# A change to a kernel

A Trainium2 kernel in Tile. Each change is traced through the code before it is run; then its result is given, and at the end why.

## The inputs

From the reference program:

~~~python
D_MODEL = 2048
BATCH = 1
SEQ = 512
DEPTH = 1
CHUNK = 64
LEFT_CHUNKS = 8
BAND = LEFT_CHUNKS + 1
D_MIX = D_MODEL
D_ATTN = D_MIX // 2
D_CONV = D_MIX - D_ATTN
HEAD_DIM = 64
N_HEADS = D_ATTN // HEAD_DIM
REL_CLIP = 256
N_REL = 2 * REL_CLIP + 1
CONV_WIDTH = 3
D_IN_PROJ = 3 * D_ATTN + 3 * D_CONV
N_GROUPS = 4
EXPERTS_PER_GROUP = 8
N_EXPERTS = N_GROUPS * EXPERTS_PER_GROUP
TOP_K_INNER = 2
D_EXPERT = 512
MOE_BLOCK = 128
EPS = 1e-6
NEG_INF = -1e30
kernel_name = "hymba_chunk_attn_shortconv_hiermoe"
_drawn_inputs = setup_inputs
def setup_inputs(seed: int = 0) -> dict:
    key = jax.random.key(seed)
    ks = jax.random.split(key, 18)
    f32 = jnp.float32
    nrm = lambda k, shape, sc: (jax.random.normal(k, shape, f32) * sc).astype(f32)
    return {
        "x": nrm(ks[0], (BATCH, SEQ, D_MODEL), 1.0),
        "norm1": 1.0 + nrm(ks[1], (DEPTH, D_MODEL), 0.02),
        "w_in": nrm(ks[2], (DEPTH, D_MODEL, D_IN_PROJ), D_MODEL ** -0.5),
        "rel_bias": nrm(ks[3], (DEPTH, N_HEADS, N_REL), 0.1),
        "conv_w": nrm(ks[4], (DEPTH, CONV_WIDTH, D_CONV), CONV_WIDTH ** -0.5),
        "g_out_attn": 1.0 + nrm(ks[5], (DEPTH, D_ATTN), 0.02),
        "g_out_conv": 1.0 + nrm(ks[6], (DEPTH, D_CONV), 0.02),
        "w_out": nrm(ks[7], (DEPTH, D_MIX, D_MODEL), D_MIX ** -0.5),
        "norm2": 1.0 + nrm(ks[8], (DEPTH, D_MODEL), 0.02),
        "w_router_group": nrm(ks[9], (DEPTH, D_MODEL, N_GROUPS), D_MODEL ** -0.5),
        "b_router_group": nrm(ks[10], (DEPTH, N_GROUPS), 0.01),
        "w_router_expert": nrm(ks[11], (DEPTH, D_MODEL, N_EXPERTS), D_MODEL ** -0.5),
        "b_router_expert": nrm(ks[12], (DEPTH, N_EXPERTS), 0.01),
        "w_gate": nrm(ks[13], (DEPTH, N_EXPERTS, D_MODEL, D_EXPERT), D_MODEL ** -0.5),
        "w_up": nrm(ks[14], (DEPTH, N_EXPERTS, D_MODEL, D_EXPERT), D_MODEL ** -0.5),
        "w_down": nrm(ks[15], (DEPTH, N_EXPERTS, D_EXPERT, D_MODEL), D_EXPERT ** -0.5),
        "norm_final": 1.0 + nrm(ks[16], (D_MODEL,), 0.02),
    }
def setup_inputs(seed=0):
    import zlib
    import numpy as np
    out = dict(_drawn_inputs(seed))
    spreads = {}
    factors = {'g_out_attn': 2.93,
     'g_out_conv': 3.88,
     'norm2': 2.875,
     'b_router_group': 6.654,
     'b_router_expert': 7.548,
     'norm_final': 2.907}
    for name, (base, spread) in spreads.items():
        noise = np.random.default_rng([zlib.crc32(name.encode()), seed]).standard_normal(out[name].shape)
        drawn = base * np.exp(spread * noise) if base else spread * noise
        out[name] = __import__('jax').numpy.asarray(drawn.astype(out[name].dtype))
    for name, factor in factors.items():
        out[name] = (out[name] * factor).astype(out[name].dtype)
    return out
~~~

## The kernel

This version passes the check below. Parts that the changes do not touch are left out, as marked.

~~~python
from contextlib import ExitStack
import numpy as np
import concourse.bass as bass
import concourse.tile as tile
from concourse import mybir
from concourse._compat import with_exitstack
from concourse.masks import make_identity
F32 = mybir.dt.float32
F32R = mybir.dt.float32r
BF = mybir.dt.bfloat16
I32 = mybir.dt.int32
AF = mybir.ActivationFunctionType
ALU = mybir.AluOpType
AX = mybir.AxisListType
PSUM = bass.MemoryType.PSUM
P = 128
S = 512
D = 2048
KT = D // P
NT = S // P
H = 16
DH = 64
NE = 32
NG = 4
# ... lines 25 to 38 stand in the diff
    _OFF[_k] = (_n, _n + _w)
    _n += _w
NSM = _n
@with_exitstack
def tile_hymba_moe_layer(ctx, tc, xr, xT, smalls, wr, b3, wv, wt, wo, wgu, wd, out):
    nc = tc.nc
    def pool(stack, name, bufs=1, space=None, side="left"):
        kw = dict(name=name, bufs=bufs, reuse_waits="tile", side=side)
        if space is not None:
            kw["space"] = space
        return stack.enter_context(tc.tile_pool(**kw))
    cs = pool(ctx, "cs")
    sm = cs.tile([P, NSM], F32, name="sm")
    def smc(k):
        a, b = _OFF[k]
        return sm[:, a:b]
    ident = cs.tile([P, P], F32, name="ident")
# ... lines 56 to 64 left out
    rs2 = cs.tile([P, NT], F32, name="rs2")
    def rsqrt(dst, src, scale, w):
        nc.vector.tensor_scalar(dst, src, scale, EPS, ALU.mult, ALU.add)
        nc.gpsimd.tensor_tensor(dst, dst, mhalf[:, 0:w], ALU.pow)
    p3p = pool(ctx, "p3p")
# ... lines 70 to 110 left out
    nc.vector.tensor_scalar(esel, smc("eidx"), smc("ecol"), None, ALU.is_equal)
# ... lines 112 to 118 left out
    for _ in range(3):
# ... lines 120 to 129 left out
    def load_first():
        raw = wrp.tile([P, 4, S], F32, name="raw", tag="raw", bufs=2)
        ws = []
        for k, n in ((0, 1), (1, 1), (2, 2)):
            nc.sync.dma_start(xTr[:, k:k + n, :], xT[:, k:k + n, :])
            nc.sync.dma_start(raw[:, k:k + n, :], wv[0, 0, :, k:k + n, :])
            if k % 2 == 0:
                ws.append([whp.tile([P, 2, S], F32R, name=m, tag=m, bufs=3) for m in ("whi", "wlo")])
# ... lines 138 to 157 left out
        for _ in range(min(n, len(fill))):
# ... lines 159 to 161 left out
    def proj_v(b):
        ps = [pp.tile([P, S], F32, name="pp", tag="pp") for _ in range(NT)]
        for c in range(4):
# ... lines 165 to 171 left out
            for hf in range(2):
                w = ws[hf] if first else split_w(raw[:, 2 * hf:2 * hf + 2, :], [P, 2, S])
                for j in range(2):
                    kt = 4 * c + 2 * hf + j
# ... lines 176 to 183 left out
    def proj_t(hb, nfill=None):
        ps = [pp.tile([P, S], F32, name="pp", tag="pp") for _ in range(2)]
        raws = [load_w(wt[hb, c], [P, 8, 256]) for c in range(2)]
        ws = [split_w(raws[0][:, 0:4, :], [P, 4, 256])]
        for s4 in range(4):
# ... lines 189 to 192 left out
            for j in range(4):
                kt = 4 * s4 + j
# ... lines 195 to 243 left out
    def attention(g, L1, R1, R2):
        seq = []
        for c in range(2):
# ... lines 247 to 252 left out
            for i in range(NT):
                for par in range(2):
                    box = []
# ... lines 256 to 266 left out
    for g in range(4):
        L1, R1, R2 = [], [], []
        ps = proj_t(g, FR)
# ... lines 270 to 279 left out
        ps = proj_t(4 + g, FR)
        drain_fill()
        for c in range(2):
            tmp = ap.tile([P, S], F32, name="tmp", tag="tmp", bufs=2)
            nc.vector.tensor_tensor(tmp, ps[c], rstdB, ALU.mult)
            for par in range(2):
                lo, hi = 64 * par, 64 * par + 64
                r1 = ap.tile([P, S], F32R, name="R1", tag="R1", bufs=4)
                r2 = ap.tile([P, S], F32R, name="R2", tag="R2", bufs=4)
# ... lines 289 to 303 left out
    for hb in range(4):
        us, ys = [], []
        ps = proj_t(8 + hb, FR)
# ... lines 307 to 310 left out
        ps = proj_t(12 + hb, FR)
# ... lines 312 to 323 left out
        ps = proj_t(16 + hb)
        if hb == 3:
# ... lines 326 to 328 left out
            mixAs = ExitStack()
            map_ = pool(mixAs, "map", side="right")
            mC, mA = [None] * 4, [None] * 4
# ... lines 332 to 349 left out
    X = xp.tile([P, NT, D], F32, name="X")
    bt = pool(ctx, "bt")
# ... lines 352 to 358 left out
    psR = pool(psB, "psR", bufs=1, space=PSUM, side="right")
# ... lines 360 to 363 left out
        sps = psR.tile([P, 2 * NT], F32, name="tr", tag="tr")
# ... lines 365 to 373 left out
    eye2 = bt.tile([P, 64], F32, name="eye2")
    nc.vector.tensor_tensor(eye2, ident[:, 0:64], ident[:, 64:P], ALU.add)
    def out_half(db, k, m, tail=None):
        ps = [psP.tile([P, S], F32, name="po", tag="po") for _ in range(NT)]
        raws = [load_w(wo[db, 2 * k + c], [P, 4, S]) for c in range(2)]
        ws = [split_w(raws[0][:, 0:2, :], [P, 2, S])]
        def prods(t, ct):
            for n, (a, bb) in enumerate(PASS):
                nc.tensor.matmul(ps[t], m[ct // 2][a][:, ct % 2, P * t:P * t + P], ws[ct // 2][bb][:, ct % 2, :],
                                 start=ct == 0 and n == 0, stop=ct == 7 and n == 2)
        def add(t):
            xs = X[:, t, S * db:S * db + S]
            nc.vector.scalar_tensor_tensor(xs, ps[t], sac[:, 4 * k + t:4 * k + t + 1], xs, ALU.mult, ALU.add)
        for s2 in range(4):
            if s2 < 3:
                o = 2 * ((s2 + 1) % 2)
                ws.append(split_w(raws[(s2 + 1) // 2][:, o:o + 2, :], [P, 2, S]))
            if tail is None or s2 < 2:
                for ct in (2 * s2, 2 * s2 + 1):
                    for t in range(NT):
                        prods(t, ct)
            if db == 0 and k == 0 and s2 == 0:
                norms()
                load_b()
        for t in range(NT):
            if tail is not None:
                prods(t, 4)
                prods(t, 5)
                tail(t, 0)
                prods(t, 6)
# ... lines 404 to 428 stand in the diff
        chunks.setdefault(e, []).extend(load_e(wgu[e, c] if c < 8 else wd[e, c - 8]) for c in cs)
# ... lines 430 to 442 stand in the diff
                tr = psR.tile([P, S], F32, name="tr", tag="tr")
                for t in range(NT):
                    nc.tensor.transpose(tr[:, P * t:P * t + P], X[:, t, P * (kt + q):P * (kt + q) + P], ident)
                xt2.append(bt.tile([P, S], F32, name="x1T", tag="x1T", bufs=2))
                nc.scalar.copy(xt2[q], tr)
# ... lines 448 to 459 stand in the diff
    lps = psR.tile([P, NT, 64], F32, name="lps", tag="tr")
    lg = rp.tile([P, NT, 36], F32, name="lg")
    OHk = [rp.tile([P, NT, NE], BF, name=f"o{k}") for k in range(2)]
    mm = [rp.tile([P, NT], F32, name=f"m{k}") for k in range(3)]
    OH = rp.tile([P, NT, NE], BF, name="OH")
# ... lines 465 to 470 stand in the diff
        for q in range(4):
            nc.tensor.transpose(tr[:, q, :], X[:, t, P * (12 + q):P * (13 + q)], ident)
        xts[t] = bt.tile([P, 4, P], F32, name="x1T", tag="x1T", bufs=2)
        nc.vector.tensor_copy(xts[t][:, 0:2, :], tr[:, 0:2, :])
        nc.scalar.copy(xts[t][:, 2:4, :], tr[:, 2:4, :])
    def first_max(m, src, n):
        o = rp.tile([P, n], F32, name="o", tag=f"o{n}", bufs=2)
        v = rp.tile([P, 1], F32, name="v", tag="v", bufs=4)
        nc.vector.tensor_reduce(m, src, AX.X, ALU.max)
        nc.vector.scalar_tensor_tensor(o, src, m, smc("desc")[:, NE - n:NE], ALU.is_equal, ALU.mult)
        nc.vector.tensor_reduce(v, o, AX.X, ALU.max)
        return o, v
    def route(t):
# ... lines 484 to 487 left out
        nc.vector.scalar_tensor_tensor(l, lps[:, t, 0:36], rs2[:, t:t + 1], smc("rb"), ALU.mult, ALU.add)
        o, v = first_max(mm[0][:, t:t + 1], l[:, 0:4], 4)
        nc.vector.tensor_scalar(o, o, v, OUT, ALU.is_lt, ALU.mult)
        em = rp.tile([P, 2, NE], F32, name="em", tag="em", bufs=2)
        nc.vector.tensor_tensor(em[:, 0, :].rearrange("p (g e) -> p g e", g=4),
                                l[:, 4:36].rearrange("p (g e) -> p g e", g=4),
                                o.unsqueeze(2).to_broadcast([P, 4, 8]), ALU.add)
        o1, o2 = OHk[0][:, t, :], OHk[1][:, t, :]
        o, v = first_max(mm[1][:, t:t + 1], em[:, 0, :], NE)
        nc.vector.tensor_scalar(o1, o, v, None, ALU.is_equal)
        nc.vector.scalar_tensor_tensor(em[:, 1, :], o1, OUT, em[:, 0, :], ALU.mult, ALU.add)
        o, v = first_max(mm[2][:, t:t + 1], em[:, 1, :], NE)
        nc.vector.tensor_scalar(o2, o, v, None, ALU.is_equal)
        nc.vector.tensor_tensor(OH[:, t, :], o1, o2, ALU.add)
# ... lines 502 to 504 left out
    with tc.manual_schedule(engines={mybir.EngineType.PE}):
        out_half(3, 1, mC, tail)
        x1_rows(NT - 1)
        route(NT - 1)
    mixCs.close()
    dense.close()
    er1 = pool(ctx, "er1", side="right")
    er2 = pool(ctx, "er2", side="right")
    ylp = pool(ctx, "ylp")
    wk = pool(ctx, "wk")
    prefetch(1, 4, 5)
    for c, pl, tag, n in ((6, ylp, "Yl", 1), (7, wk, "xg", 2)):
        w = pl.tile([P, D], F32, name="w", tag=tag, bufs=n)
# ... lines 518 to 524 stand in the diff
    psX = pool(ctx, "psX", space=PSUM)
    def rt(shape, name, dt=F32, keep=False):
        return (wk if keep else rtp).tile(shape, dt, name=name)
    iota1 = smc("iota1")
    g2b = smc("g2")
    def select(blocks, col):
        n = sum(w for w, _, _ in blocks)
        Sm = wk.tile([P, NT, n], F32, name="Sm", tag="Sm", bufs=2)
        for w, o, c in blocks:
            nc.vector.tensor_tensor(Sm[:, :, o:o + w], iota1[:, 0:w].unsqueeze(1).to_broadcast([P, NT, w]),
                                    col(c).to_broadcast([P, NT, w]), ALU.is_equal)
        return Sm
    rkp = psL.tile([P, NT, NE], F32, name="rkp", tag="lg")
    RW = rt([P, NT, 2, NE], "RW", keep=True)
    RK, wtok = RW[:, :, 0, :], RW[:, :, 1, :]
    Sm = wk.tile([P, NT, 2 * SLOT], F32, name="Sm", tag="Sm", bufs=2)
    xg = wk.tile([P, KT, 2 * SLOT], F32, name="xg", tag="xg", bufs=2)
    def first_gather(pss, k0, t):
        for i, ps in enumerate(pss):
            for q in range(4):
                kt = k0 + 4 * i + q
                nc.tensor.matmul(ps[:, q, :], X[:, t, P * kt:P * kt + P], Sm[:, t, :],
                                 start=t == 0 and q == 0, stop=t == NT - 1 and q == 3)
            if t == NT - 1:
                kt = k0 + 4 * i
                nc.vector.tensor_tensor(xg[:, kt:kt + 4, :], ps,
                                        g2b[:, kt:kt + 4].unsqueeze(2).to_broadcast([P, 4, P]), ALU.mult)
    with tc.manual_schedule(engines={mybir.EngineType.PE}):
        xps = [psX.tile([P, 4, P], F32, name="xps", tag="gx", bufs=3) for _ in range(2)]
        def rank(t):
# ... lines 555 to 557 left out
            nc.vector.scalar_tensor_tensor(RK[:, t, :], rkp[:, t, :], 1.0, OH[:, t, :], ALU.add, ALU.mult)
            return nc.vector.tensor_tensor(Sm[:, t, :].rearrange("p (e s) -> p e s", e=2),
                                    iota1.unsqueeze(1).to_broadcast([P, 2, SLOT]),
                                    RK[:, t, 0:2].unsqueeze(2).to_broadcast([P, 2, SLOT]), ALU.is_equal)
        rank(0)
        rank(1)
        first_gather(xps, 0, 0)
        rank(2)
        first_gather(xps, 0, 1)
        first_gather(xps[0:1], 0, 2)
# ... lines 568 to 587 stand in the diff
            todo.pop(0)()
    def gate_up(xg, blocks, ch, fill, pre=None):
        pss = [psX.tile([P, S], F32, name="gu", tag="gx", bufs=3) for _ in blocks]
        for c in range(8):
            w = ch[c].rearrange("p (j g f) -> p j g f", j=2, g=2)
            if pre is not None:
                pre(c)
            for (n, o, _), ps in zip(blocks, pss):
                for j in range(2):
                    for g in range(2):
                        r = 64 * g if n == SLOT else 64 * j + 32 * g
                        q = 2 * c + j if n == SLOT else c
                        nc.tensor.matmul(ps[r:r + n, :], xg[:, 2 * c + j, o:o + n], w[:, j, g, :],
                                         start=q == 0, stop=q == (KT - 1 if n == SLOT else 7))
            run(fill if isinstance(fill, int) else fill[c])
        return pss
    def act1(n, ps, rcol):
        sg = bt.tile([n, S], F32, name="sg", tag="junk", bufs=1)
        if n == SLOT:
            a = bt.tile([SLOT, S], F32, name="a", tag="r1", bufs=1)
            nc.scalar.activation(sg, ps[0:64, :], AF.Silu, scale=rcol[0:64])
            nc.vector.scalar_tensor_tensor(a, ps[64:128, :], rcol[64:128], sg, ALU.mult, ALU.mult)
            return a
        g2 = bt.tile([SLOT, S], F32, name="g2t", tag="x1T", bufs=2)
        a = g2[0:32, :]
        nc.scalar.copy(g2, ps[64:128, :])
        nc.vector.tensor_tensor(sg, ps[0:32, :], g2[0:32, :], ALU.add)
        nc.scalar.activation(sg, sg, AF.Silu, scale=rcol[0:32])
        nc.vector.tensor_tensor(a, ps[32:64, :], g2[32:64, :], ALU.add)
        nc.vector.scalar_tensor_tensor(a, a, rcol[0:32], sg, ALU.mult, ALU.mult)
        return a
    def act2(n, a):
        tp = psM.tile([P, 4, n], F32, name="mp", tag="cb", bufs=3)
        for f in range(4):
            nc.tensor.transpose(tp[:, f, :], a[:, P * f:P * f + P], ident[0:n, 0:n])
        aT = wk.tile([P, 4, n], F32, name="aT", tag="aT", bufs=2)
        nc.scalar.copy(aT, tp)
        return aT
    def down(parts, ch, Yh, Yl, mid):
        ws = [ch[8 + db].rearrange("p (f c) -> p f c", f=4) for db in range(4)]
        def block(n, r0, aT, wc, db):
            k = P // n
            ps = psX.tile([P, 256], F32, name="dn", tag="dn", bufs=2)
# ... lines 631 to 635 left out
            for q in range(k):
                c0 = 512 * db + 256 * q
                src, wq = ps[n * q:n * q + n, :], wc[n * q:n * q + n]
                nc.scalar.activation(Yh[r0:r0 + n, c0:c0 + 256], src, AF.Copy, scale=wq)
                nc.vector.scalar_tensor_tensor(Yl[r0:r0 + n, c0:c0 + 256], src, wq,
                                               Yh[r0:r0 + n, c0:c0 + 256].bitcast(F32), ALU.mult, ALU.subtract)
        for db in range(4):
            if db == 2:
                run(mid)
            for p in parts:
                if p[0] == SLOT or db % 2:
                    block(*p, db if p[0] == SLOT else db - 1)
    def slot_t(Sm, w):
        tp = psM.tile([w, S], F32, name="mp", tag="cb", bufs=3)
        for t in range(NT):
            nc.tensor.transpose(tp[:, P * t:P * t + P], Sm[:, t, :], ident)
# ... lines 652 to 673 stand in the diff
    xe = rt([P, NE], "xe", keep=True)
    xtot = rt([P, 1], "xtot", keep=True)
    ctl = rt([1, NE + 1], "ctl", I32, keep=True)
# ... lines 677 to 685 stand in the diff
        for t in range(NT):
            nc.tensor.matmul(cntp, onesb, OH[:, t, :], start=t == 0, stop=t == NT - 1)
        cnt, key, cmp = (rt([P, NE], n) for n in ("cnt", "key", "cmp"))
        keyc, rankc = rt([P, 1], "keyc"), rt([P, 1], "rankc")
        cntc = rt([P, 1], "cntc")
        nc.vector.tensor_copy(cnt, cntp)
        nc.vector.scalar_tensor_tensor(key, cnt, 32.0, smc("rev"), ALU.mult, ALU.add)
        nc.vector.tensor_tensor(cmp, key, esel, ALU.mult)
# ... lines 694 to 700 stand in the diff
        nc.vector.tensor_reduce(cntc, cnt, AX.X, ALU.add)
        return cntc
    def by_tokens():
        tp = psR.tile([64, S], F32, name="rwt", tag="tr")
        for t in range(NT):
            nc.tensor.transpose(tp[:, P * t:P * t + P], RW[:, t, :, :].rearrange("p k e -> p (k e)"), ident)
        T = rt([64, S], "RWT")
        nc.scalar.copy(T, tp)
        return T
    def by_place(cntc, T):
        pl = psL.tile([P, NT + 1, 2, NE], F32, name="pl", tag="lg")
# ... lines 712 to 718 stand in the diff
        nc.vector.tensor_copy(npos, pl[:, NT, 1, :])
    def weights():
        gs = rt([P, NT], "gs")
        gd = rt([P, NT, 4], "gd")
        w1 = rt([P, NT], "w1")
        w2 = rt([P, NT], "w2")
        nc.vector.tensor_tensor(gd, lg[:, :, 0:4], mm[0].unsqueeze(2).to_broadcast([P, NT, 4]), ALU.subtract)
        nc.scalar.activation(gd, gd, AF.Exp)
        nc.vector.tensor_reduce(gs, gd, AX.X, ALU.add)
        nc.vector.tensor_tensor(w2, mm[2], mm[1], ALU.subtract)
        nc.scalar.activation(w2, w2, AF.Exp)
        nc.vector.scalar_tensor_tensor(w1, w2, 1.0, gs, ALU.add, ALU.mult)
        nc.vector.reciprocal(w1, w1)
# ... lines 732 to 762 stand in the diff
    def first(c):
        if c in (2, 4):
            ps = psX.tile([P, 4, P], F32, name="xps", tag="gx", bufs=3)
            for t in range(NT):
                first_gather([ps], 4 * c // 2 + 4, t)
        if c == 1:
            box["cntc"] = counts()
            box["rhs"] = weights()
        if c == 3:
            box["T"] = by_tokens()
        if c == 4:
            by_place(box["cntc"], box["T"])
        if c == 5:
            box["WT"] = slots(box["rhs"])
        if c == 7:
            slots_by_place(box["WT"])
    with tc.manual_schedule(engines={mybir.EngineType.PE}), tc.issue_after(sel_end.ins):
        ps_first, = gate_up(xg, [(SLOT, 0, 0)], chunks[0], 0, first)
    rstack.close()
    psB.close()
    psM = pool(ctx, "psM", space=PSUM, side="right")
    yhp = pool(ctx, "yhp")
    def sq3(ap2, a):
        return ap2.rearrange("p (a b) -> p a b", a=a)
    def pick(dst, m, row, sc, a):
        nc.vector.tensor_tensor(sc, m, row.unsqueeze(1).to_broadcast([P, a, NE]), ALU.mult)
        nc.vector.tensor_reduce(dst, sc, AX.X, ALU.add)
    def order():
        for k in range(4):
            nc.vector.tensor_copy(W32[32 * k:32 * k + 32, 0:NE - LIGHT], WRv[0:32, 0, LIGHT:NE])
        for j, h in enumerate(HEAVY):
# ... lines 794 to 799 stand in the diff
                                smc("thr").unsqueeze(1).to_broadcast([P, NE, 8]), ALU.is_gt)
# ... lines 801 to 808 stand in the diff
        rm = bt.tile([P, NT, 2, SLOT], F32, name="rm", tag="r1", bufs=1)
# ... lines 810 to 816 stand in the diff
    def ytile():
        Yh = yhp.tile([P, D], F32R, name="Yh", tag="Yh", bufs=1)
        Yl = ylp.tile([P, D], F32R, name="Yl", tag="Yl", bufs=1)
        return Yh, Yl
    def overflow_tables():
        nonlocal ovt
        ovt = bt.tile([P, 4, NT * NOV], F32, name="ovt", tag="ovt", bufs=1)
        RKo, Wo = (sq3(ovt[:, k, :], NT) for k in range(2))
        ta = yhp.tile([P, D], F32, name="ta", tag="Yh", bufs=1)
        tb = ylp.tile([P, D], F32, name="tb", tag="Yl", bufs=1)
        cmp = sq3(ta[:, 0:1024], NE)
        EO, df = sq3(ta[:, 1024:1536], NOV), sq3(ta[:, 1536:2048], NOV)
        ge, mo = sq3(tb[:, 0:512], NOV), sq3(tb[:, 512:1024], NOV)
        st, ob, eo = tb[:, 1024:1056], tb[:, 1056:1072], tb[:, 1072:1088]
        nc.vector.tensor_tensor(cmp, eidx.unsqueeze(1).to_broadcast([P, NE, NE]),
                                eidx.unsqueeze(2).to_broadcast([P, NE, NE]), ALU.is_lt)
        pick(st, cmp, xe, cmp, NE)
        oi = eidx[:, 0:NOV].unsqueeze(2).to_broadcast([P, NOV, NE])
        nc.vector.tensor_tensor(df, oi, st.unsqueeze(1).to_broadcast([P, NOV, NE]), ALU.subtract)
        nc.vector.tensor_tensor(EO, df, xe.unsqueeze(1).to_broadcast([P, NOV, NE]), ALU.is_lt)
        nc.vector.tensor_scalar(ge, df, 0.0, None, ALU.is_ge)
        nc.vector.tensor_tensor(EO, EO, ge, ALU.mult)
        nc.vector.scalar_tensor_tensor(df, df, float(SLOT), cap.unsqueeze(1).to_broadcast([P, NOV, NE]),
                                       ALU.mult, ALU.add)
        nc.vector.tensor_tensor(df, df, EO, ALU.mult)
        nc.vector.tensor_reduce(ob, df, AX.X, ALU.add)
        pick(eo, EO, perm, df, NOV)
        nc.vector.tensor_copy(ovi, eo[0:1, :])
        for t in range(NT):
            pick(RKo[:, t, :], EO, RWv[:, t, 0, :], mo, NOV)
            nc.vector.tensor_tensor(RKo[:, t, :], RKo[:, t, :], ob, ALU.subtract)
            pick(Wo[:, t, :], EO, RWv[:, t, 1, :], mo, NOV)
# ... lines 849 to 870 stand in the diff
            nc.vector.tensor_copy(arr[:, :, 0:NOV - 1], tmp[:, :, 0:NOV - 1])
        tmpi = wk.tile([1, NOV], I32, name="shi", tag="shi", bufs=1)
        nc.vector.tensor_copy(tmpi[:, 0:NOV - 1], ovi[:, 1:NOV])
        nc.vector.tensor_copy(ovi[:, 0:NOV - 1], tmpi[:, 0:NOV - 1])
    def overflow():
        nblk = nc.values_load(ctl[0:1, NE:NE + 1], min_val=0, max_val=NOV - 1,
                              skip_runtime_bounds_check_because="1024 picks fill at most 15 further blocks of 64")
        with tc.If(nblk > 0):
            overflow_tables()
            with tc.For_i(0, nblk):
                overflow_block()
            for t in range(NT):
                for db in range(4):
                    sumsq_f(t, db)
    def full(c, o):
        return c, [(SLOT, o, c)]
    def half(c, o):
        return c, [(32, o, c)]
    mids = [i for i in range(2, LIGHT) if i not in HEAVY]
# ... lines 890 to 896 stand in the diff
        return [[0, 1], [2, 3]] if len(unit) == 4 else [[i] for i in range(len(unit))]
    loads = [(u[i][0], c) for u in units for g in groups(u) for cs in (range(8), range(8, 12)) for i in g for c in cs]
    loads = loads[:6] + loads[8:]
    regs = {}
    used = [0]
    def pump(n):
# ... lines 903 to 909 stand in the diff
                e = slice(pos, pos + 1)
            else:
                if pos not in regs:
                    regs[pos] = nc.sync.value_load(ctl[0:1, pos:pos + 1], min_val=0, max_val=NE - 1)
                e = bass.ds(regs[pos], 1)
            src = wgu[e, c] if c < 8 else wd[e, c - 8]
            chunks.setdefault(pos, []).append(load_e(src.rearrange("o p f -> (o p) f")))
    nfb = None
    ssf = rt([P, NT, 4], "ssf", keep=True)
    rsf = rt([P, NT], "rsf", keep=True)
    prev = []
    def sumsq_f(t, db, src=None):
        jnk = bt.tile([P, S], F32, name="jnk", tag="junk", bufs=1)
        nc.scalar.activation(jnk, ACC[:, t, S * db:S * db + S] if src is None else src, AF.Square, accum_out=ssf[:, t, db:db + 1])
    def rcol(c):
        return WRv[:, 1, c:c + 1]
    def wcol(n, c):
        return WRv[:, 0, c:c + 1] if n == SLOT else W32[:, c - LIGHT:c - LIGHT + 1]
    def rkcol(c):
# ... lines 929 to 937 stand in the diff
        Sm, xg, gu_ = cur
        cur = None
# ... lines 940 to 958 stand in the diff
            acts = []
            for i in turn:
                e, blocks = units[p][i]
                if p == 0 and i == 0:
                    pss = [ps_first]
                    order()
                    cur = rows(1)
                else:
                    pss = gate_up(xg, blocks, chunks[e], plan[i][0], pre)
                pump(8 if p or i else 6)
                acts.append([act1(n, ps, rcol(c)) for (n, _, c), ps in zip(blocks, pss)])
            for i, act in zip(turn, acts):
# ... lines 971 to 985 stand in the diff
        run(len(todo))
# ... lines 987 to 993 stand in the diff
                for r in (0, SLOT):
                    nc.tensor.matmul(tp[r:r + SLOT, P * t:P * t + P], Sm[:, t, SLOT * i:SLOT * i + SLOT], ident,
                                     start=True, stop=True)
            ST = bt.tile([P, S], F32R, name="ST", tag="x1T", bufs=2)
            nc.vector.tensor_copy(ST, tp)
            return ST
        def down1(db, aT, wc, ch, Y):
            w = ch[8 + db].rearrange("p (f c) -> p f c", f=4)
            ps = psX.tile([P, 256], F32, name="dn", tag="dn", bufs=2)
# ... lines 1003 to 1006 left out
            for hh in range(2):
                sl = slice(512 * db + 256 * hh, 512 * db + 256 * hh + 256)
                src, wh = ps[64 * hh:64 * hh + 64, :], wc[64 * hh:64 * hh + 64]
                nc.scalar.activation(Y[0:64, sl], src, AF.Copy, scale=wh)
                nc.vector.scalar_tensor_tensor(Y[64:128, sl], src, wh, Y[0:64, sl].bitcast(F32),
                                               ALU.mult, ALU.subtract)
        def comb1(ST, Y, t, db):
            sl = slice(S * db, S * db + S)
            cb = psM.tile([P, S], F32, name="cb", tag="cb", bufs=3)
            nc.tensor.matmul(cb, ST[:, P * t:P * t + P], Y[:, sl], start=True, stop=True)
            nc.vector.tensor_tensor(ACC[:, t, sl], ACC[:, t, sl], cb, ALU.add)
        def gain(q):
            tp = psM.tile([P, S], F32, name="mp", tag="cb", bufs=3)
            for k in range(4):
                nc.tensor.transpose(tp[:, P * k:P * k + P], smc("nf")[:, 4 * q + k:4 * q + k + 1].to_broadcast([P, P]),
                                    ident)
# ... lines 1023 to 1028 left out
        for i, (c, blocks) in enumerate(units[p]):
# ... lines 1030 to 1036 left out
            if i == 0:
                ST = slot_t2(i)
# ... lines 1039 to 1048 left out
        ST = STs[0]
        for db in range(4):
# ... lines 1051 to 1055 left out
        for t, ps in enumerate(ends):
# ... lines 1057 to 1062 left out
    cur = (Sm, xg, [])
    for p in range(len(units)):
        if cur is None:
            cur = rows(p)
        if p == len(units) - 1:
            nfb = wk.tile([P, D], F32, name="nfb", tag="xg", bufs=2)
        with tc.manual_schedule(engines={mybir.EngineType.PE}):
            step(p) if p < len(units) - 1 else last_step(p)
    overflow()
    for t in range(NT):
        nc.vector.tensor_reduce(rsf[:, t:t + 1], ssf[:, t, :], AX.X, ALU.add)
        rsqrt(rsf[:, t:t + 1], rsf[:, t:t + 1], 1.0 / D, 1)
        for db in range(4):
            sl = slice(S * db, S * db + S)
            nc.vector.scalar_tensor_tensor(ACC[:, t, sl], ACC[:, t, sl], rsf[:, t:t + 1],
                                           nfb[:, sl], ALU.mult, ALU.mult)
            nc.sync.dma_start(out[:, t, sl], ACC[:, t, sl])
def _layout(inputs):
    f = np.float32
    g = {k: np.asarray(v) for k, v in inputs.items()}
    x = g["x"][0]
    A = {}
    A["xr"] = x.reshape(NT, P, D).transpose(1, 0, 2)
    A["xT"] = x.T.reshape(KT, P, S).transpose(1, 0, 2)
    def col(v):
        return v.reshape(-1, P).T
    rb = np.concatenate([g["b_router_group"][0], g["b_router_expert"][0]])
    cst = {
        "g1": col(g["norm1"][0]),
        "gout": np.concatenate([col(g["g_out_attn"][0]), col(g["g_out_conv"][0])], axis=1),
        "g2": col(g["norm2"][0]),
        "nf": col(g["norm_final"]),
        "cw": g["conv_w"][0].reshape(3, 8, P).transpose(2, 1, 0).reshape(P, 24),
        "rb": np.broadcast_to(rb, (P, 36)),
# ... lines 1097 to 1102 stand in the diff
                                        np.where(np.arange(32) >= LIGHT, 32, 64)).astype(f), (P, 32)),
        "thr": np.broadcast_to(np.arange(0, 512, 64, dtype=f), (P, 8)),
    }
    A["smalls"] = np.concatenate([cst[k] for k, _ in _COLS], axis=1)
    wr = np.concatenate([g["w_router_group"][0], g["w_router_expert"][0], np.zeros((D, 28), f)], axis=1)
    A["wr"] = wr.reshape(KT, P, 64).transpose(1, 0, 2)
    dist = 384 + np.arange(P)[:, None] - np.arange(S)[None, :]
    idx = np.clip(dist, -256, 256) + 256
    idx = np.where((np.arange(P)[:, None] < 64) & (np.arange(S)[None, :] >= 448), 513, idx)
    rel = np.concatenate([g["rel_bias"][0], np.full((H, 1), NEG, f)], axis=1)
    A["b3"] = rel[:, idx].reshape(8, 2, P, S).transpose(0, 2, 1, 3)
    w = g["w_in"][0]
    A["wv"] = w[:, 2048:3072].reshape(4, 4, P, 2, S).transpose(3, 0, 2, 1, 4)
    wt = np.concatenate([w[:, 0:1024], w[:, 1024:2048], w[:, 5120:6144], w[:, 4096:5120], w[:, 3072:4096]], axis=1)
    A["wt"] = wt.reshape(2, 8, P, 20, 256).transpose(3, 0, 2, 1, 4)
    A["wo"] = g["w_out"][0].reshape(4, 4, P, 4, S).transpose(3, 0, 2, 1, 4)
    gu = np.stack([g["w_gate"][0], g["w_up"][0]], axis=2)
    A["wgu"] = gu.reshape(NE, 8, 2, P, 2, 512).transpose(0, 1, 3, 2, 4, 5).reshape(NE, 8, P, 2048)
    A["wd"] = g["w_down"][0].reshape(NE, 4, P, 4, S).transpose(0, 3, 2, 1, 4).reshape(NE, 4, P, D)
    return {k: np.ascontiguousarray(v, dtype=v.dtype) for k, v in A.items()}
_INS = ["xr", "xT", "smalls", "wr", "b3", "wv", "wt", "wo", "wgu", "wd"]
def kernel(**inputs):
# ... lines 1125 to 1130 left out
    for name in _INS:
        a = A[name]
        arrays[f"in_{name}_dram"] = a
        args.append(nc.dram_tensor(f"in_{name}_dram", a.shape, mybir.dt.from_np(a.dtype), kind="ExternalInput").ap())
    args.append(nc.dram_tensor("out_0_dram", (P, NT, D), F32, kind="ExternalOutput").ap())
# ... lines 1136 to 1140 left out
~~~

## The check

Each version is built for the chip and then run in the instruction-level simulator with its race detector on. The run must end, and the outputs must be finite and agree with the reference within bounds. A version can fail by a data race, a semaphore race, a deadlock, NaN or inf, wrong values, a read of memory that it has not written, or a refusal by the build. The simulator fills memory that was never written with NaN and refuses most reads of bytes that still belong to an earlier tile. Tile gives a tile its slot at its first write; tiles of one tag take their slots in the order in which the code first writes them, while other ready work may be reordered; a deadlock over slots is found when the kernel is built.

## Change 1, to the kernel above

~~~diff
--- before.py
+++ after.py
@@ -25,14 +25,14 @@
 EG = 8
 SLOT = 64
 NOV = 16
-RING = 11
+RING = 14
 HEAVY = (2, 3)
 LIGHT = 22
 EPS = 1e-6
 NEG = -1e30
 OUT = -1e30
 _COLS = [("g1", 16), ("gout", 16), ("g2", 16), ("nf", 16), ("cw", 24), ("rb", 36),
-         ("iota1", 64), ("desc", 32), ("ecol", 1), ("eidx", 32), ("thr", 8), ("rev", 32), ("cap", 32)]
+         ("iota1", 64), ("desc", 32), ("ecol", 1), ("tok", 4), ("eidx", 32), ("thr", 8), ("rev", 32), ("cap", 32)]
 _OFF = {}
 _n = 0
 for _k, _w in _COLS:
@@ -404,25 +404,21 @@
                 prods(t, 7)
                 tail(t, 1)
             add(t)
-    er1 = er2 = ACC = None
+    er1 = er2 = R2 = None
     nload = [0]
     chunks = {}
     def load_e(src):
         n = nload[0]
         nload[0] += 1
-        if n < 25:
-            k = n % 15
-        else:
-            k = (n - 25) % RING
-            k = 10 + k if k < 5 else k - 5
+        k = n % RING
         if k < 6:
             t = P3[:, 2048 * k:2048 * k + 2048]
         elif k < 10:
-            t = ACC[:, k - 6, :]
+            t = R2[:, k - 6, :]
         elif k < 12:
             t = er1.tile([P, 2048], F32, name="ew1", tag="ew1", bufs=2)
         else:
-            t = er2.tile([P, 2048], F32, name="ew2", tag="ew2", bufs=3)
+            t = er2.tile([P, 2048], F32, name="ew2", tag="ew2", bufs=2)
         nc.sync.dma_start(t, src)
         return t
     def prefetch(e, *cs):
@@ -430,13 +426,24 @@
     def sumsq(db, t):
         junk = bt.tile([P, S], F32, name="junk", tag="junk", bufs=1)
         nc.scalar.activation(junk, X[:, t, S * db:S * db + S], AF.Square, accum_out=ssq2[:, t, db:db + 1])
-    for db in range(3):
+    dp = pool(ctx, "dp", space=bass.MemoryType.DRAM)
+    xd = dp.tile([S, D], F32, name="xd")
+    def keep_rows(t, c0, c1):
+        nc.gpsimd.dma_start(xd[P * t:P * t + P, c0:c1], X[:, t, c0:c1])
+    for db in range(4):
         out_half(db, 0, mA)
         if db == 0:
             mixed.close()
+        if 0 < db < 3:
+            prefetch(0, *range(3 * db - 3, 3 * db))
+    mixAs.close()
+    accp = pool(ctx, "accp")
+    R2 = accp.tile([P, NT, D], F32, name="R2")
+    for db in range(3):
         out_half(db, 1, mC)
         for t in range(NT):
             sumsq(db, t)
+            keep_rows(t, S * db, S * db + S)
         for kt in range(4 * db, 4 * db + 4, 2):
             xt2 = []
             for q in range(2):
@@ -448,12 +455,8 @@
             for q in range(2):
                 nc.tensor.matmul(lgp[64 * q:64 * q + 64, :], wrr[:, kt + q, :], xt2[q], start=kt == 0, stop=kt == 10)
         if db < 2:
-            prefetch(0, *range(3 * db, 3 * db + 3))
-    out_half(3, 0, mA)
-    mixAs.close()
-    accp = pool(ctx, "accp")
-    ACC = accp.tile([P, NT, D], F32, name="ACC")
-    prefetch(1, 0, 1, 2, 3)
+            prefetch(1, 2 * db, 2 * db + 1)
+    ACC = X
     rp = pool(ctx, "rp")
     lgT = bt.tile([P, S], F32, name="lgT", tag="r1", bufs=1)
     nc.scalar.copy(lgT, lgp)
@@ -465,6 +468,7 @@
     xts = {}
     def x1_rows(t):
         sumsq(3, t)
+        keep_rows(t, 3 * S, D)
         nc.vector.tensor_reduce(rs2[:, t:t + 1], ssq2[:, t, :], AX.X, ALU.add)
         rsqrt(rs2[:, t:t + 1], rs2[:, t:t + 1], 1.0 / D, 1)
         tr = psP.tile([P, 4, P], F32, name="tr3", tag="po")
@@ -518,7 +522,6 @@
         nc.sync.dma_start(w, wgu[0, c])
         chunks[0].insert(c, w)
     prefetch(1, 6, 7)
-    prefetch(0, 8)
     rstack = ExitStack()
     rtp = pool(rstack, "rtp")
     psPs.close()
@@ -568,20 +571,18 @@
         sel_end = rank(3)
         first_gather(xps[1:2], 4, 2)
         first_gather(xps, 0, 3)
-    def gather_units(Sm, w):
+    def gather_units(idx, w):
+        xr_ = wk.tile([w, D], F32, name="xr_", tag="xr_", bufs=1)
+        nc.gpsimd.indirect_dma_start(out=xr_, out_offset=None, in_=xd[:, :],
+                                     in_offset=bass.IndirectOffsetOnAxis(ap=idx, axis=0))
         xg = wk.tile([P, KT, w], F32, name="xg", tag="xg", bufs=2)
-        box = []
-        def unit(kt):
-            if kt % 4 == 0:
-                box.append(psX.tile([P, 4, w], F32, name="xps", tag="gx", bufs=3))
-            ps = box[-1]
-            for t in range(NT):
-                nc.tensor.matmul(ps[:, kt % 4, :], X[:, t, P * kt:P * kt + P], Sm[:, t, :],
-                                 start=t == 0, stop=t == NT - 1)
-            if kt % 4 == 3:
-                nc.vector.tensor_tensor(xg[:, kt - 3:kt + 1, :], ps,
-                                        g2b[:, kt - 3:kt + 1].unsqueeze(2).to_broadcast([P, 4, w]), ALU.mult)
-        return xg, [lambda kt=kt: unit(kt) for kt in range(KT)]
+        def unit(k):
+            ps = psX.tile([P, 4, w], F32, name="xps", tag="gx", bufs=3)
+            for q in range(4):
+                nc.tensor.transpose(ps[:, q, :], xr_[:, P * (k + q):P * (k + q) + P], ident[0:w, 0:w])
+            nc.vector.tensor_tensor(xg[:, k:k + 4, :], ps,
+                                    g2b[:, k:k + 4].unsqueeze(2).to_broadcast([P, 4, w]), ALU.mult)
+        return xg, [lambda k=k: unit(k) for k in range(0, KT, 4)]
     todo = []
     def run(n):
         for _ in range(min(n, len(todo))):
@@ -652,22 +653,22 @@
         ST = bt.tile([w, S], F32R, name="ST", tag="x1T", bufs=2)
         nc.vector.tensor_copy(ST, tp)
         return ST
-    def comb(ST, Yh, Yl, w, t, db, base):
+    def comb(ST, Yh, Yl, w, t, db):
         sl = slice(S * db, S * db + S)
         cb = psM.tile([P, S], F32, name="cb", tag="cb", bufs=3)
         nc.tensor.matmul(cb, ST[:, P * t:P * t + P], Yh[0:w, sl], start=True, stop=False)
         nc.tensor.matmul(cb, ST[:, P * t:P * t + P], Yl[0:w, sl], start=False, stop=True)
-        nc.vector.tensor_tensor(ACC[:, t, sl], base[:, t, sl], cb, ALU.add)
-    def comb_units(Sm, Yh, Yl, w, base):
+        nc.vector.tensor_tensor(ACC[:, t, sl], ACC[:, t, sl], cb, ALU.add)
+    def comb_units(Sm, Yh, Yl, w):
         box = []
         us = [lambda: box.append(slot_t(Sm, w))]
         for db in range(4):
             for t in range(NT):
-                us.append(lambda t=t, db=db: comb(box[0], Yh, Yl, w, t, db, base))
+                us.append(lambda t=t, db=db: comb(box[0], Yh, Yl, w, t, db))
         return us
-    eidx, cap = smc("eidx"), smc("cap")
+    eidx, cap, tok = smc("eidx"), smc("cap"), smc("tok")
     NV = NE + len(HEAVY)
-    MT = rt([64, 2, NE], "MT")
+    MT = rt([96, 3, NE], "MT")
     nc.gpsimd.memset(MT, 0.0)
     perm = rt([P, NE], "perm", keep=True)
     npos = rt([P, NE], "npos", keep=True)
@@ -677,9 +678,10 @@
     ovi = rt([1, NOV], "ovi", I32, keep=True)
     RWv = rt([P, NT, 2, NE], "RWv", keep=True)
     RKh = rt([P, NT, len(HEAVY)], "RKh", keep=True)
-    WRv = rt([P, 2, NV], "WRv", keep=True)
+    WRv = rt([P, 3, NV], "WRv", keep=True)
+    idx = rt([P, 16], "idx", I32, keep=True)
     W32 = rt([P, NV - LIGHT], "W32", keep=True)
-    Wh = rt([P, NT, len(HEAVY), 2], "Wh", keep=True)
+    Wh = rt([P, NT, len(HEAVY), 3], "Wh", keep=True)
     ovt = None
     def counts():
         cntp = psL.tile([P, NE], F32, name="cntp", tag="lg")
@@ -694,7 +696,7 @@
         nc.vector.tensor_reduce(keyc, cmp, AX.X, ALU.add)
         nc.vector.tensor_scalar(cmp, key, keyc, None, ALU.is_gt)
         nc.vector.tensor_reduce(rankc, cmp, AX.X, ALU.add)
-        for k in range(2):
+        for k in range(3):
             q = slice(NE * k, NE * k + NE)
             nc.vector.tensor_scalar(MT[q, k, :], eidx[q], rankc[q], None, ALU.is_equal)
         nc.vector.tensor_tensor(cnt, cnt, esel, ALU.mult)
@@ -712,7 +714,7 @@
         for k, col in enumerate((smc("ecol"), cntc)):
             nc.tensor.matmul(pl[:, NT, k, :], col[0:NE].to_broadcast([NE, P]), MT[0:NE, 0, :], start=True, stop=True)
         for t in range(NT):
-            nc.tensor.matmul(pl[:, t, :, :], T[:, P * t:P * t + P], MT, start=True, stop=True)
+            nc.tensor.matmul(pl[:, t, :, :], T[:, P * t:P * t + P], MT[0:64, 0:2, :], start=True, stop=True)
         nc.vector.tensor_copy(ctl[:, 0:NE], pl[0:1, NT, 0, :])
         nc.vector.tensor_copy(RWv, pl[:, 0:NT])
         nc.vector.tensor_copy(perm, pl[:, NT, 0, :])
@@ -732,31 +734,32 @@
         nc.vector.tensor_tensor(w2, w2, w1, ALU.mult)
         rhs = []
         for k, wgt in enumerate((w1, w2)):
-            r = rt([P, NT, 2, NE], f"rhs{k}")
+            r = rt([P, NT, 3, NE], f"rhs{k}")
             nc.vector.tensor_tensor(r[:, :, 0, :], OHk[k], wgt.unsqueeze(2).to_broadcast([P, NT, NE]), ALU.mult)
             nc.vector.tensor_tensor(r[:, :, 1, :], OHk[k], rs2.unsqueeze(2).to_broadcast([P, NT, NE]), ALU.mult)
+            nc.vector.tensor_tensor(r[:, :, 2, :], OHk[k], tok.unsqueeze(2).to_broadcast([P, NT, NE]), ALU.mult)
             rhs.append(r)
         nc.vector.tensor_tensor(wtok, rhs[0][:, :, 0, :], rhs[1][:, :, 0, :], ALU.add)
         return rhs
     def slots(rhs):
-        wt_ = psR.tile([64, P], F32, name="wt", tag="tr")
+        wt_ = psR.tile([96, P], F32, name="wt", tag="tr")
         for k in range(2):
             tmp = rtp.tile([P, NT, NE], F32, name="tmp", tag="tmp", bufs=1)
             rr = rt([P, NT], f"rr{k}")
             nc.vector.tensor_tensor(tmp, OHk[k], RK, ALU.mult)
             nc.vector.tensor_reduce(rr, tmp, AX.X, ALU.add)
-            rm = rtp.tile([P, NT, 2, SLOT], F32, name="rm", tag="rm", bufs=1)
+            rm = bt.tile([P, NT, 2, SLOT], F32, name="rm", tag="r1", bufs=1)
             for d in range(2):
                 nc.vector.tensor_tensor(rm[:, :, d, :], iota1.unsqueeze(1).to_broadcast([P, NT, SLOT]),
                                         rr.unsqueeze(2).to_broadcast([P, NT, SLOT]), ALU.is_equal)
             for t in range(NT):
                 nc.tensor.matmul(wt_, rhs[k][:, t, :, :], rm[:, t, :, :],
                                  start=k == 0 and t == 0, stop=k == 1 and t == NT - 1)
-        WT = rt([64, P], "WT")
+        WT = rt([96, P], "WT")
         nc.scalar.copy(WT, wt_)
         return WT
     def slots_by_place(WT):
-        wp = psR.tile([P, 2, NE], F32, name="wp", tag="tr")
+        wp = psR.tile([P, 3, NE], F32, name="wp", tag="tr")
         nc.tensor.matmul(wp, WT, MT, start=True, stop=True)
         nc.vector.tensor_copy(WRv[:, :, 0:NE], wp)
     box = {}
@@ -794,6 +797,12 @@
             nc.vector.tensor_scalar(RKh[:, :, j:j + 1], RWv[:, :, 0, h:h + 1], -float(SLOT), None, ALU.add)
             nc.vector.tensor_copy(Wh[:, :, j, 0:1], RWv[:, :, 1, h:h + 1])
             nc.vector.tensor_copy(Wh[:, :, j, 1:2], rs2.unsqueeze(2))
+            nc.vector.tensor_copy(Wh[:, :, j, 2:3], tok.unsqueeze(2))
+        for u, unit in enumerate(units):
+            for _, blocks in unit if u else ():
+                for n, o, c in blocks:
+                    if c < NE:
+                        set_idx(u, n, o, c)
         ta = ylp.tile([P, NE, 8], F32, name="ta", tag="Yl", bufs=1)
         nc.vector.tensor_tensor(npos, npos, cap, ALU.subtract)
         nc.vector.tensor_tensor(ta, npos.unsqueeze(2).to_broadcast([P, NE, 8]),
@@ -801,8 +810,12 @@
         nc.vector.tensor_reduce(xe, ta, AX.X, ALU.add)
         nc.vector.tensor_reduce(xtot, xe, AX.X, ALU.add)
         nc.vector.tensor_copy(ctl[:, NE:NE + 1], xtot[0:1, :])
+    def set_idx(u, n, o, c):
+        r = o if n == SLOT else 64 * (o // 64)
+        nc.vector.tensor_copy(idx[o:o + n, u:u + 1], WRv[r:r + n, 2, c:c + 1])
     def order_heavy(j):
         slot_values(WRv[:, :, NE + j], RKh[:, :, j:j + 1], Wh[:, :, j, :])
+        set_idx(units.index(Hv[j]), 32, SLOT, NE + j)
         for k in range(4):
             nc.vector.tensor_copy(W32[32 * k:32 * k + 32, NE - LIGHT + j:NE - LIGHT + j + 1], WRv[0:32, 0, NE + j:NE + j + 1])
     def slot_values(dst, rkcol, vals):
@@ -810,7 +823,7 @@
         for d in range(2):
             nc.vector.tensor_tensor(rm[:, :, d, :], iota1.unsqueeze(1).to_broadcast([P, NT, SLOT]),
                                     rkcol.to_broadcast([P, NT, SLOT]), ALU.is_equal)
-        lp = psM.tile([P, 2], F32, name="mp", tag="cb", bufs=3)
+        lp = psM.tile([P, 3], F32, name="mp", tag="cb", bufs=3)
         for t in range(NT):
             nc.tensor.matmul(lp, rm[:, t, :, :], vals[:, t, :], start=t == 0, stop=t == NT - 1)
         nc.vector.tensor_copy(dst, lp)
@@ -849,22 +862,24 @@
     def overflow_block():
         e = nc.sync.value_load(ovi[0:1, 0:1], min_val=0, max_val=NE - 1)
         RKo, Wo, tmp = (sq3(ovt[:, k, :], NT) for k in range(3))
-        rhs_o = sq3(ovt[:, 3, 0:2 * NT], NT)
+        rhs_o = sq3(ovt[:, 3, 0:3 * NT], NT)
         So = select([(SLOT, 0, 0)], lambda c: RKo[:, :, 0:1])
-        xo, us = gather_units(So, SLOT)
+        nc.vector.tensor_copy(rhs_o[:, :, 0:1], Wo[:, :, 0:1])
+        nc.vector.tensor_copy(rhs_o[:, :, 1:2], rs2.unsqueeze(2))
+        nc.vector.tensor_copy(rhs_o[:, :, 2:3], tok.unsqueeze(2))
+        wro = wk.tile([P, 3], F32, name="wro", tag="wro", bufs=1)
+        slot_values(wro, RKo[:, :, 0:1], rhs_o)
+        nc.vector.tensor_copy(idx[0:SLOT, 0:1], wro[0:SLOT, 2:3])
+        xo, us = gather_units(idx[0:SLOT, 0:1], SLOT)
         for u in us:
             u()
-        nc.vector.tensor_copy(rhs_o[:, :, 0:1], Wo[:, :, 0:1])
-        nc.vector.tensor_copy(rhs_o[:, :, 1:2], rs2.unsqueeze(2))
-        wro = wk.tile([P, 2], F32, name="wro", tag="wro", bufs=1)
-        slot_values(wro, RKo[:, :, 0:1], rhs_o)
         ch = [load_e(wgu[bass.ds(e, 1), c].rearrange("o p f -> (o p) f")) for c in range(8)]
         ps, = gate_up(xo, [(SLOT, 0, 0)], ch, 0)
         ch += [load_e(wd[bass.ds(e, 1), c].rearrange("o p f -> (o p) f")) for c in range(4)]
         aT = act2(SLOT, act1(SLOT, ps, wro[:, 1:2]))
         Yh, Yl = ytile()
         down([(SLOT, 0, aT, wro[:, 0:1])], ch, Yh, Yl, 0)
-        for u in comb_units(So, Yh, Yl, SLOT, ACC):
+        for u in comb_units(So, Yh, Yl, SLOT):
             u()
         for arr in (RKo, Wo):
             nc.vector.tensor_copy(tmp[:, :, 0:NOV - 1], arr[:, :, 1:NOV])
@@ -890,7 +905,7 @@
     N = [[full(mids[i], 0), full(mids[i + 1], SLOT)] for i in range(0, len(mids), 2)]
     Hv = [[(h, [(SLOT, 0, h), (32, SLOT, NE + j)]), half(LIGHT + j, 96)] for j, h in enumerate(HEAVY)]
     Q = [[half(c + k, 32 * k) for k in range(4)] for c in range(LIGHT + len(HEAVY), NE, 4)]
-    units = [[full(0, 0), full(1, SLOT)], Q[0], Hv[0], Hv[1]] + N[:-2] + [Q[1]] + N[-2:]
+    units = [[full(0, 0), full(1, SLOT)], Q[0], N[0], Hv[0], Hv[1]] + N[1:-2] + [Q[1]] + N[-2:]
     def groups(unit):
         if unit is units[0]:
             return [[0, 1]]
@@ -903,7 +918,7 @@
         used[0] += n
         while nload[0] < len(loads):
             m = nload[0]
-            if used[0] < m + 1 - (15 if m < 36 else RING):
+            if used[0] < m + 1 - RING:
                 break
             pos, c = loads[m]
             if pos < 2:
@@ -929,9 +944,9 @@
         return RWv[:, :, 0, c:c + 1] if c < NE else RKh[:, :, c - NE:c - NE + 1]
     def rows(p):
         Sm = select([b for _, bl in units[p] for b in bl], rkcol)
-        return (Sm,) + gather_units(Sm, P)
+        return (Sm,) + gather_units(idx[:, p:p + 1], P)
     def gather_to(g, n):
-        while len(g) > KT - n:
+        while len(g) > 4 - n:
             g.pop(0)()
     def step(p):
         nonlocal cur, prev
@@ -940,19 +955,19 @@
         todo.extend(prev)
         if p:
             cur = rows(p + 1)
-            todo.extend([lambda g=cur[2], n=n: gather_to(g, n + 1) for n in range(KT)])
+            todo.extend([lambda g=cur[2], n=n: gather_to(g, n + 1) for n in range(4)])
         if p == 1:
             for j in range(len(HEAVY)):
                 todo.insert(-4 * j - 2, lambda j=j: order_heavy(j))
         Yh, Yl = ytile()
         def pre(c):
-            gather_to(gu_, min(KT, 2 * (c + c % 2) + 4))
+            gather_to(gu_, min(4, (c + c % 2) // 2 + 1))
         if p == 0:
             plan = [(0, 0, 0, 0)] * 2
         elif len(units[p]) == 4:
             plan = [(1, 0, 0, 0), (1, 3, 0, 0), (1, 2, 1, 0), (1, 2, 1, 0)]
         else:
-            plan = [((2, 2, 2, 2, 2, 2, 1, 1), 4, 1, 1), (1, 2, 1, 1)]
+            plan = [(1, 2, 1, 1), (1, 2, 1, 1)]
         turns = groups(units[p])
         left = len(units[p])
         for turn in turns:
@@ -971,15 +986,15 @@
                 e, blocks = units[p][i]
                 _, gap, aft, mid = plan[i]
                 left -= 1
-                if p == 0:
-                    gather_to(cur[2], 4 * i + 2)
+                if p == 0 and i:
+                    gather_to(cur[2], 2)
                 if left == 0:
                     gap = max(gap, len(todo) - aft - mid)
                 run(gap)
                 aTs = [act2(n, a) for (n, _, _), a in zip(blocks, act)]
                 run(aft)
                 if left == 0:
-                    prev = comb_units(Sm, Yh, Yl, 2 * SLOT, ACC if p else X)
+                    prev = comb_units(Sm, Yh, Yl, 2 * SLOT)
                     prev.pop(0)()
                 down([(n, o, aT, wcol(n, c)) for (n, o, c), aT in zip(blocks, aTs)], chunks[e], Yh, Yl, mid)
                 pump(4)
@@ -987,7 +1002,7 @@
     def last_step(p):
         Sm, xg, gu_ = cur
         todo.extend(prev)
-        gather_to(gu_, KT)
+        gather_to(gu_, 4)
         def slot_t2(i):
             tp = psM.tile([P, S], F32, name="mp", tag="cb", bufs=3)
             for t in range(NT):
@@ -1097,6 +1112,7 @@
         "iota1": np.broadcast_to(np.arange(1, 65, dtype=f), (P, 64)),
         "desc": np.broadcast_to(np.arange(32, 0, -1, dtype=f), (P, 32)),
         "ecol": np.arange(P, dtype=f).reshape(P, 1) % 32,
+        "tok": (np.arange(P).reshape(P, 1) + P * np.arange(NT)).astype(f),
         "eidx": np.broadcast_to(np.arange(32, dtype=f), (P, 32)),
         "rev": np.broadcast_to(np.concatenate([[4e5, 2e5], np.arange(29, -1, -1)]).astype(f), (P, 32)),
         "cap": np.broadcast_to(np.where(np.isin(np.arange(32), HEAVY), 96,
~~~

### Trace

**Step 1, hunks in order.**
- Constants: RING goes 11→14, and `_COLS` gains `tok` (4 columns).
- `load_e`: slot is `n % 14`; P3 takes 0-5, R2 6-9, er1 10-11, er2 12-13 (bufs 3→2).
- Dense part: adds a DRAM tile `xd` and `keep_rows`. All four k=0 halves run first, R2 is allocated earlier, and `ACC = X`.
- `x1_rows` stores the last quarter. `prefetch(0, 8)` goes.
- `gather_units`: indirect DMA into `xr_` (bufs=1), then four transpose units, tag `gx`.
- `comb` adds in place.
- MT, WRv, Wh, rhs, wt_, WT and wp gain a third plane. `idx` is I32 [P,16]. `rm` moves to tag `r1`.
- `order`, `set_idx`, `order_heavy`, `slot_values` and `overflow_block` carry token numbers.
- `units` places N[0] before Hv. `pump` uses RING.
- `step`: 4 gather units instead of 16; the plan for two-expert units becomes `[(1, 2, 1, 1), (1, 2, 1, 1)]`.
- `last_step`: `gather_to(gu_, 4)`. The layout adds `tok`.

**Step 2, ring.** Do prefetches match `loads`? Expert 0 c0-5 are n=0..5 (P3), expert 1 c0-3 are 6..9 (R2), c4-5 are 10,11 (er1), c6-7 are 12,13 (er2). `loads[:6] + loads[8:]` begins with the same 14. In `pump`, m=14 needs used ≥ 1; after `pump(6)` m runs 14..19, reusing slots 0..5, whose readers were emitted in the first gate_up. R2 is a tile before n=6. The ring agrees.

**Step 3, dense reorder.** P3 is now overwritten after `out_half(1, 0)`. The old code wrote it before `out_half(1, 1, mC)`, so mC is not in it. What else P3 holds is in left-out lines. X receives both halves before `sumsq` and `keep_rows`.

**Step 4, token numbers.** rhs planes are weight, rs2, tok; lhsT has 96 columns and wt_ 96 rows. MT is zeroed as [96,3,32] and written at q=0:32, 32:64, 64:96 for k=0,1,2, so wp is [128,3,32]. `T` has 64 rows and meets `MT[0:64, 0:2, :]`. Each slot sums one integer up to 511; an empty slot gives token 0 with rs2 0, so its activation is 0. The values are finite and in bounds.

**Step 5, is every idx row written?** There are 1+1+1+2+6+1+2 = 14 units, within 16 columns. N writes 0:64 and 64:128. Q writes offsets 0, 32, 64, 96 from WRv rows 0, 0, 64, 64, which hold the duplicated slots. Hv writes 0:64 and 96:128 in `order`, and 64:96 in `order_heavy` during step 1. `rows(3)` for Hv[0] is called in step 2, and step 1 ends with `run(len(todo))`. Covered.

**Step 6, `xr_` with one buffer.** Step 0 leaves two units of rows(1) undone, then step 1 calls `rows(2)`. The second DMA must await transposes k=8 and 12. These stand in `pre(c)` of step 1's first gate_up, ahead of any transpose of rows(2) on PE, and need only the first `xr_`. No cycle.

**Step 7, `xd` and space.** `xd` is a Tile DRAM tile; writes and gathers both name it, so Tile orders them. `xr_` adds 8 KiB, er2 gives 8 KiB back, and the rest is a few hundred bytes; the total cannot be formed.

**Step 8, step 1 (Q[0]) by hand.** todo is c0..c15, g0..g3. `insert(-2)` puts H0 between g1 and g2; `insert(-6)` on length 21 lands at index 15, before c15. Two gate_ups run 16 entries: c0..c14 and H1. c15 is still pending when `down` of expert 0 comes. Does that block? `Yh` is `bufs=1`, and its new first write waits for c15, the last reader of the old Yh. For n=32 `down` issues only two blocks (db odd), which fit `dn` with bufs=2 without any evacuation. Then `run(gap)` with gap 3 issues c15. PE gets through. Step 1 survives narrowly.

**Step 9, step 2 (N[0], two full experts).** `todo.extend(prev)`: `prev.pop(0)()` already took the slot transpose, so 16 combs remain, then 4 gathers. `groups` gives [[0],[1]]. Turn [0]:
- `gate_up` with fill 1 over eight c: c0..c7.
- left becomes 1, so gap is not raised; `run(2)`: c8, c9.
- act2, then `run(aft=1)`: c10.
- `down(..., mid=1)` begins with c11..c15 outstanding.

The old plan ran 14 + 4 = 18 before act2, past all 16.

In `down`, SLOT blocks run at each db. db=0 takes one `dn` buffer and db=1 the other (`tag="dn", bufs=2`). Their evacuations are `nc.scalar.activation(Yh[r0:r0 + n, ...])` and the write of Yl. These are the first writes of step 2's Yh and Yl, from `ytile()`, each `bufs=1`. Their slots belong to step 1's Yh and Yl until the last comb, c15, has read them (`Yh[0:w, sl]`, `Yl[0:w, sl]`).

At db=2 `run(mid)` issues only c11. Then the third block's matmul needs a `dn` buffer.

**Step 10, can reordering break it?** The third block waits for a `dn` release; that waits for the evacuation; that waits for the Yh slot; that waits for c15. c15 is a PE matmul emitted after the third block, in the second expert's gate_up. The steps run under `tc.manual_schedule(engines={mybir.EngineType.PE})`, so PE keeps code order and c15 cannot move ahead. ACT and DVE freedom does not help, since the evacuation has no slot. Lines 631-635 hold the block's matmuls and are left out, but the `dn` tile and evacuation are printed. The cycle is closed.

**Step 11, the rest.** Overflow uses idx column 0, rhs_o [P,4,3] within 64 columns, and wro [P,3]; shapes agree. In-place combs touch X after unit 0's gather emitted its reads, and later gathers use `xd`.

**Step 12, weighing.** Values, indices and the ring close; space and the unseen P3 content remain slight risks. The slot cycle of step 2 is independent of data and exists on every allowed schedule. The forecast is a deadlock found while the kernel is built: `dn`, then Yh/Yl, then c15 behind the third down block.

Verdict before the run: it deadlocks (chance of passing: 5 in 100).

### Result

The version deadlocked.

~~~text
DeadlockException: Deadlock detected!
Tile xr__7384 (needed by I-7387, InstDMACopy from kernel.py::576) is waiting for a slot of tag 'xr_' (without tag= or offset=, a tile's tag is its name) of pool 'wk' (bufs=1); all of that tag's slots are held by xr__7037.
Tile Sm_7380 (needed by I-7381, InstTensorTensor from kernel.py::537) is waiting for a slot of tag 'Sm' (without tag= or offset=, a tile's tag is its name) of pool 'wk' (bufs=2); all of that tag's slots are held by Sm_6397, Sm_7033.
Tile Yh_7042 (needed by I-7149, InstActivation from kernel.py::640) is waiting for a slot of tag 'Yh' (without tag= or offset=, a tile's tag is its name) of pool 'yhp' (bufs=1); all of that tag's slots are held by Yh_6405.
Tile dn_7170 (needed by I-7171, InstMatmult from kernel.py::634) is waiting for a slot of tag 'dn' (without tag= or offset=, a tile's tag is its name) of pool 'psX' (bufs=2); all of that tag's slots are held by dn_7140, dn_7153.
Tile ew1_7207 (needed by I-7208, InstDMACopy from kernel.py::422) is waiting for a slot of tag 'ew1' (without tag= or offset=, a tile's tag is its name) of pool 'er1' (bufs=2); all of that tag's slots are held by ew1_7013, ew1_7015.
If the tiles on a line above must be live at the same time, raise bufs= for their tag or give some of them another tag.
  line 1152, in kernel: with _tile.TileContext(nc) as tc:
~~~

## Why change 1 failed

Another version passed the same check. Against the failing version:

~~~diff
--- before.py
+++ after.py
@@ -967,7 +967,7 @@
         elif len(units[p]) == 4:
             plan = [(1, 0, 0, 0), (1, 3, 0, 0), (1, 2, 1, 0), (1, 2, 1, 0)]
         else:
-            plan = [(1, 2, 1, 1), (1, 2, 1, 1)]
+            plan = [((2, 2, 2, 2, 2, 2, 1, 1), 2, 0, 0), (1, 0, 0, 0)]
         turns = groups(units[p])
         left = len(units[p])
         for turn in turns:
@@ -987,7 +987,7 @@
                 _, gap, aft, mid = plan[i]
                 left -= 1
                 if p == 0 and i:
-                    gather_to(cur[2], 2)
+                    gather_to(cur[2], 4)
                 if left == 0:
                     gap = max(gap, len(todo) - aft - mid)
                 run(gap)
~~~

The message reports a slot cycle. `plan = [(1, 2, 1, 1), (1, 2, 1, 1)]` meets it at `step(2)`, the first two-expert unit after step 0. `todo` holds 16 combs of the previous unit, c0 to c15, then 4 gather entries. Before the first expert's `down`, 8 + 2 + 1 = 11 combs are issued, and `run(mid)` at db 2 adds c11.

Blocks db 0 and 1 hold both `dn` slots (dn_7140, dn_7153). Their evacuation, I-7149, is the first write of Yh_7042. The single `Yh` slot stays with Yh_6405 until c12 to c15 have read it. Those combs stand behind the third block on PE, whose order `manual_schedule` fixes, and that block needs dn_7170. The lines for `xr_`, `Sm` and `ew1` are likely downstream: their releases wait on PE work in or behind the stopped block.

The deciding rule comes from the code: with `Yh` at `bufs=1` and `dn` at `bufs=2`, every old comb must precede the third full block. The earlier kernel issued 14 + 4 = 18 entries before `act2`, which protected it.

The repair's `((2, 2, 2, 2, 2, 2, 1, 1), 2, 0, 0)` issues 14 + 2 = 16, exactly the combs, before `down`. This cures the cycle. `gather_to(cur[2], 4)` only empties step 0's gather list earlier and does not touch this cycle; it alone was not run.

On a chip. The build stops while the instructions are being ordered, so no program exists and nothing reaches a chip.

The trace in hindsight. The forecast was right. Steps 9 and 10 decided it, and the message names the same `dn` and `Yh` slots; the step is at least 2, since Sm_6397 was made before Yh_6405, an order that step 0 does not give.

Step 7 is false at "the rest is a few hundred bytes": the two rhs tiles grow by 512 bytes each, 1024 together, and about 1.4 KiB with MT, WRv, idx, Wh and tok. Moving `rm` out of `rtp` gives 2048 bytes back there.

The counts of steps 2, 5, 6 and 8 hold on recount. Step 3 left P3's other content to left-out lines, and step 10 left the matmuls of `block` there. The passing version keeps both the allocation and the reordered dense part, which settles the doubts on space and P3 for the check. No second fault was named.

To carry over. When a change shortens a fill plan or the work list that it drains, count for each step how many of the previous unit's readers are issued before the new unit's output tile is first written. With PE order fixed, all PE readers of a `bufs=1` tile must come before the matmul that needs one more PSUM slot than the tag has, when the evacuations that would free that tag's slots are the first writes of the next tile in that `bufs=1` slot.
